# A change to a kernel

A Trainium2 kernel in raw Bass. Each change is traced through the code before it is run; then its result is given, and at the end why.

## The inputs

From the reference program:

~~~python
D_MODEL = 1024
BATCH = 1
SEQ = 512
DEPTH = 1
PLE_DIM = 256
ATTN_HEADS = 8
ATTN_KV_HEADS = 2
ATTN_HEAD_DIM = 64
ATTN_GROUPS = ATTN_HEADS // ATTN_KV_HEADS
WINDOW = 128
ATTN_BLOCK = 128
ROPE_THETA = 10000.0
DN_HEADS = 4
DN_HEAD_DIM = 128
DN_CONV = 4
DN_CHUNK = 64
D_FF = 4 * D_MODEL
EPS = 1e-6
ATTN_Q = ATTN_HEADS * ATTN_HEAD_DIM
ATTN_KV = ATTN_KV_HEADS * ATTN_HEAD_DIM
DN_W = DN_HEADS * DN_HEAD_DIM
MIX_WIDTH = ATTN_Q + DN_W
SPLIT_SIZES = (ATTN_Q, ATTN_KV, ATTN_KV, DN_W, DN_W, DN_W, DN_W, DN_HEADS, DN_HEADS)
D_IN = sum(SPLIT_SIZES)
CONV_CH = 3 * DN_W
RET_HEADS = 4
RET_DK = 128
RET_DV = 256
RET_CHUNK = 128
DIFF_HEADS = 4
DIFF_DK = 128
DIFF_DV = 256
Q_BLOCK = 128
N_GROUPS = 4
EXPERTS_PER_GROUP = 8
N_EXPERTS = 32
TOP_K = 2
D_EXPERT = 512
MOE_BLOCK = 128
RET_QK = 512
RET_V = 1024
DIFF_QK = 1024
DIFF_V = 1024
IN_OFFSETS = (512, 1024, 2048, 3072, 4096, 5120, 6144, 7168)
D_IN_2 = 8192
_drawn_inputs = setup_inputs
def setup_inputs(seed=0):
    out = dict(first_inputs(seed))
    for name, value in second_inputs(seed + 1).items():
        if name != "x":
            out[name + "_2"] = value
    return out
def setup_inputs(seed=0):
    import zlib
    import numpy as np
    out = dict(_drawn_inputs(seed))
    spreads = {}
    factors = {'sinks': 4.029,
     'norm_ple': 12.241,
     'lam_k2_2': 2.759,
     'diff_norm_2': 3.633,
     'b_router_expert_2': 3.697,
     'norm_final_2': 8.466,
     'b_router_group_2': 3.398}
    for name, (base, spread) in spreads.items():
        noise = np.random.default_rng([zlib.crc32(name.encode()), seed]).standard_normal(out[name].shape)
        drawn = base * np.exp(spread * noise) if base else spread * noise
        out[name] = __import__('jax').numpy.asarray(drawn.astype(out[name].dtype))
    for name, factor in factors.items():
        out[name] = (out[name] * factor).astype(out[name].dtype)
    return out
~~~

## The kernel

This version passes the check below. Parts that the changes do not touch are left out, as marked.

~~~python
from contextlib import ExitStack
import numpy as np
import concourse.bass as bass
from concourse import mybir
F32 = mybir.dt.float32
F32R = mybir.dt.float32r
I32 = mybir.dt.int32
ALU = mybir.AluOpType
ACT = mybir.ActivationFunctionType
AX = mybir.AxisListType.X
P = 128
D = 1024
# ... lines 13 to 29 left out
CHUNK = 2048
# ... lines 31 to 86 left out
def build(nc, IN, out):
    ctx = ExitStack()
    with ctx:
# ... lines 90 to 103 left out
        def place(name, at, shape, dtype=F32):
            n = int(np.prod(shape[1:]))
            assert at + n <= slab_floats, (name, at + n)
            names[name] = nc.alloc_sbuf_tensor_at(name, shape, dtype, offset=base + 4 * at)
            return names[name]
        o_raw = 0
        o_whi = o_raw + RAW * CHUNK
        o_wlo = o_whi + PAIR * CHUNK
        o_h = o_wlo + PAIR * CHUNK
# ... lines 113 to 117 left out
        raw = place("raw", o_raw, [P, RAW, CHUNK])
        whi = place("whi", o_whi, [P, PAIR, CHUNK], F32R)
        wlo = place("wlo", o_wlo, [P, PAIR, CHUNK], F32R)
# ... lines 121 to 150 left out
        def unit(w, c0, cols=T, rows=(4, 4), done=None, on=None):
            u, at, mine = len(unit_chunks), 0, []
            if done is None:
                where = on if on is not None else 1 - unit_side[-1] if unit_side else 0
                unit_nth.append(unit_side.count(where))
                unit_side.append(where)
            for i, r in enumerate(rows):
# ... lines 158 to 174 left out
        def split_chunk(pool, n):
# ... lines 176 to 182 left out
            nc.gpsimd.tensor_tensor(wlo[:, s, 0:w], raw[:, r, 0:w], whi[:, s, 0:w].bitcast(F32),
                                    ALU.subtract).then_inc(split_done, 1)
        def chunk_high(act, n):
# ... lines 186 to 190 left out
            nc.scalar.activation(whi[:, s, 0:w], raw[:, r, 0:w], ACT.Copy).then_inc(split_hi, 1)
        def chunk_low(dve, n):
# ... lines 193 to 195 left out
            nc.vector.tensor_tensor(wlo[:, s, 0:w], raw[:, r, 0:w], whi[:, s, 0:w].bitcast(F32), ALU.subtract).then_inc(split_done, 1)
# ... lines 197 to 205 left out
        def linear(pe, u, a, feature_major=True, ready=None, between=None, inside=(), only=None, free=None, by_tile=False, parts=None):
# ... lines 207 to 210 left out
            for i, n in enumerate(mine):
                _, rows, cols = chunks[n]
                if only is not None and i != only:
                    k0 += rows
                    continue
                if parts is None or k0:
# ... lines 217 to 219 left out
                if by_tile and k0 == 0:
                    assert feature_major and n != mine[-1] and not inside
                    for k in range(rows):
                        if parts is not None and k < rows - 1:
                            pe.wait_ge(parts, k + 1)
                        elif parts is not None:
                            pe.wait_ge(split_done, n + 1)
                        if ready is not None and ready[1] + k >= 0:
                            pe.wait_ge(ready[0], ready[1] + k + 1)
                        for m in range(4):
                            c = slice(m * P, m * P + P)
                            if k == 0 and nth(u) >= 1:
                                pe.wait_ge(lin_free[side(u)], 4 * nth(u) - 3 + m)
                            if k == 0 and free is not None and m in free:
# ... lines 234 to 236 left out
                    if between is not None:
# ... lines 238 to 240 left out
                for m in range(4):
                    c = slice(m * P, m * P + P)
                    if k0 == 0 and nth(u) >= 1:
                        pe.wait_ge(lin_free[side(u)], 4 * nth(u) - 3 + m)
                    if k0 == 0 and free is not None and m in free:
                        pe.wait_ge(*free[m])
                    for k in range(rows):
                        kk = k0 + k
                        if ready is not None and m == 0 and ready[1] + kk >= 0:
# ... lines 250 to 263 left out
                if k0 == 0 and between is not None:
                    between()
                k0 += rows
        def linear_tile(pe, u, a, m):
            hi, lo = a
            n, = unit_chunks[u]
            c = slice(m * P, m * P + P)
# ... lines 271 to 274 left out
            wh = whi[:, n % PAIR, 0:CHUNK].rearrange("p (k n) -> p k n", n=T)
            wl = wlo[:, n % PAIR, 0:CHUNK].rearrange("p (k n) -> p k n", n=T)
# ... lines 277 to 279 left out
        w_in = IN["w_in"][0]
# ... lines 281 to 289 left out
        w_o = IN["w_o"][0]
# ... lines 291 to 293 left out
        w_up, w_down = IN["w_up"][0], IN["w_down"][0]
# ... lines 295 to 301 left out
        for c in (0, T):
            U_proj.append(unit(IN["w_ple_proj"][0], c, rows=(2,)))
            U_gate.append(unit(IN["w_ple_gate"][0], c))
        ple_end = len(chunks)
        w2 = IN["w_in_2"][0]
# ... lines 307 to 311 left out
        for c in (0, T):
            U_gr.append(unit(w2, W_GR + c))
            U_ro.append(unit(IN["w_ret_o_2"][0], c))
# ... lines 315 to 329 left out
        for part in range(2):
            for i in range(2):
                at = part * 4 * P
                chunks.append((IN["w_diff_o_2"][0][at:at + 4 * P, T * i:T * i + T].rearrange("(k p) n -> p k n", p=P), 4, T))
                if part == 0:
# ... lines 335 to 338 left out
        U_out = [unit(IN["w_out_2"][0], c) for c in (0, T)]
# ... lines 340 to 357 left out
        def squares(act, i, ready, tiles=range(KT), by=None):
            for k in tiles:
# ... lines 360 to 362 left out
                nc.scalar.activation(norm_sq[:, k % 2, :], hT[:, k, :], ACT.Square,
                                     scale=D ** -0.5 if by is None else by[:, k:k + 1]).then_inc(nrm_sq, 1)
# ... lines 365 to 389 left out
        def scale_tiles(dve, gain, shift=None, halfway=None, early_low=None):
            at = 8 * n_split[0]
            n_split[0] += 1
            def low(k):
                dve.wait_ge(nrm_hi, at + k + 1)
                hi = xhi[:, k, :].bitcast(F32)
                if shift is None:
                    ins = nc.vector.tensor_tensor(xlo[:, k, :], norm_x[:, k % 2, :], hi, ALU.subtract)
                else:
                    ins = nc.vector.scalar_tensor_tensor(xlo[:, k, :], norm_x[:, k % 2, :], shift[:, k:k + 1], hi,
                                                         ALU.add, ALU.subtract)
                ins.then_inc(x_ready, 1)
            for k in range(KT):
                if k == 5 and halfway is not None:
# ... lines 404 to 408 left out
                if early_low is not None and k < 3:
                    early_low(k)
                    low(k)
                elif k >= 1 and not (early_low is not None and k == 3):
                    low(k - 1)
            low(KT - 1)
        def high_tiles(act, j, shift=None, after=None):
            for k in range(KT):
                if k == 3 and after is not None:
                    after()
                act.wait_ge(nrm_t, 8 * j + k + 1)
                if shift is None:
                    ins = nc.scalar.activation(xhi[:, k, :], norm_x[:, k % 2, :], ACT.Copy)
# ... lines 422 to 503 left out
        inv_l, inv_a, inv_t = (quad(n, o_c + 2048 * i) for i, n in enumerate(("inv_l", "inv_a", "inv_t")))
        kbg, v_beta, k_end, a_qk = (quad(n, o_c + 2048 * (3 + i)) for i, n in enumerate(("kbg", "v_beta", "k_end", "a_qk")))
# ... lines 506 to 536 left out
        def residual_tile(dve, u, r, m, norm=None, gain=None):
            dve.wait_ge(lin_full, 4 * u + m + 1)
            if gain is None:
# ... lines 540 to 544 left out
            if norm is not None and r >= 2:
# ... lines 546 to 551 left out
        def blocks_in(eng, which):
            for b in which:
                at = slice(B * b, B * b + B)
                eng.dma_start(low16[at], tri_l[at, :, at].rearrange("j q i -> q j i")).then_inc(l_in, 16)
        def blocks_back(eng, k, dst, done):
            for b in range(NB):
                at = slice(B * b, B * b + B)
# ... lines 559 to 579 left out
        def ada_load(act, s):
# ... lines 581 to 584 left out
            k, part = s // 6, s % 6
            act.dma_start(ada_w[s % 3][:], IN["w_ada_2"][0][k * P:k * P + P, part * D:part * D + D]).then_inc(ada_in[s % 3], 16)
        def ada_step(dve, s):
            if s >= ADA:
                return
            k, part = s // 6, s % 6
            dve.wait_ge(ada_in[s % 3], 16 * (s // 3 + 1))
            acc, c = ada_acc[:, part * D:part * D + D], vec[:, v_c + k:v_c + k + 1]
# ... lines 593 to 618 left out
        def fold_part(dve, part):
            dve.wait_ge(ada_done, ADA)
            if part:
                dve.wait_ge(fold_sum, part)
            nc.vector.transpose(fold_t[:], ada_acc[:, part * D:part * D + D]).then_inc(fold_turn, 1)
            dve.wait_ge(fold_turn, part + 1)
            nc.vector.tensor_reduce(fold[:, part * S32:part * S32 + S32], fold_t[:].rearrange("p (c q) -> p c q", q=S32),
# ... lines 626 to 637 left out
        def mod_out(dve, full, c0, n, at, scaled=None):
            dve.wait_ge(mod_full, 1)
            nc.vector.tensor_tensor(mod[:, c0:c0 + n], at, vec[:, v_bada + c0:v_bada + c0 + n], ALU.add).then_inc(mod_done, 1)
            if scaled is not None:
# ... lines 642 to 670 left out
        def rotary_dve(dve, u, x, first):
            low, high = slice(0, P // 2), slice(P // 2, P)
            for m in range(4):
                n = first + m
# ... lines 675 to 683 left out
        def tokens_out(act, u, dst):
            for m in range(4):
                act.wait_ge(lin_full, 4 * u + m + 1)
                nc.scalar.activation(dst[:, m, :], bank(u, m), ACT.Copy).then_inc(lin_free[side(u)], 1)
# ... lines 688 to 697 left out
        with phase() as block:
            @block.sync
            def _(sp):
                sp.dma_start(cbase[:], IN["k_base"][:, 0:4 * P]).then_inc(consts_in, 16)
                for t in range(TT):
                    sp.dma_start(x_tok[:, t, :], IN["x"][0, t * P:t * P + P, :]).then_inc(x_in[t], 16)
                stream_in(sp, PHASE["win"] - 6)
                sp.dma_start(a_log[:], IN["a_log"][0].partition_broadcast(P)).then_inc(ab_in, 16)
                sp.dma_start(dt_bias[:], IN["dt_bias"][0].partition_broadcast(P)).then_inc(ab_in, 16)
                sp.dma_start(c_attn[:], IN["k_attn"]).then_inc(attn_c, 16)
                sp.dma_start(sinks[:], IN["sinks"][0].partition_broadcast(P)).then_inc(sink_in, 16)
                sp.dma_start(c_delta[:, 0:P], IN["k_delta"][:, 0:P]).then_inc(d_c, 16)
                sp.dma_start(c_delta[:, P:], IN["k_delta"][:, (1 + FIRST) * P:]).then_inc(d_c, 16)
# ... lines 711 to 725 left out
                sp.dma_start(p_tok[:], IN["p"][0, 0].rearrange("(t p) n -> p t n", p=P)).then_inc(p_in, 16)
                stream_in(sp, ple_end)
                sp.wait_ge(ple_mul, KT)
                sp.dma_start(c_rot[:], IN["k_mix2"][:, 0:2 * P]).then_inc(rot_in, 16)
                sp.dma_start(inv_freq[:], IN["k_mix2"][:, 2 * P + RH * T:2 * P + RH * T + 8]).then_inc(rot_in, 16)
                sp.dma_start(pos_i[:], IN["positions_2"][0].partition_broadcast(P)).then_inc(pos_in, 16)
# ... lines 732 to 734 left out
                for h in range(RH):
                    if h >= 2:
                        sp.wait_ge(ret_mask, TT * (h - 1))
                    sp.dma_start(decay[:, h % 2, :], IN["k_mix2"][:, 2 * P + h * T:2 * P + h * T + T]).then_inc(decay_in[h % 2], 16)
# ... lines 739 to 745 left out
            def _(pool):
# ... lines 747 to 750 left out
                for k in range(4):
                    c = slice(k * T, k * T + T)
# ... lines 753 to 769 left out
            def _(pe):
# ... lines 771 to 790 left out
                for i, u in enumerate(U_dn):
# ... lines 792 to 809 left out
                for half, n in enumerate(kv_chunks):
# ... lines 811 to 820 left out
                    for t in range(TT):
                        c = slice(t * P, t * P + P)
# ... lines 823 to 851 left out
                def scores(i):
# ... lines 853 to 857 left out
                    for j in range(4):
                        h = 4 * g + j
                        r = slice(AHD * (h % 2), AHD * (h % 2) + AHD)
# ... lines 861 to 1069 left out
                for quarter, (ups, downs) in enumerate(U_mlp):
                    for i, u in enumerate(ups):
# ... lines 1072 to 1077 left out
                    for i, u in enumerate(downs):
# ... lines 1079 to 1144 left out
            def _(act):
                at = 0
                for name, n in vec_parts:
                    flat = IN[name]
# ... lines 1149 to 1152 left out
                act.dma_start(conv_rows[:], IN["conv_w"][0].rearrange("j (r c) -> (j r) c", c=P)).then_inc(vecs_in, 16)
# ... lines 1154 to 1164 left out
                for k in (6, 7):
                    act.wait_ge(turned, k + 1)
                    nc.scalar.activation(hT[:, k, :], ps[:, k, :], ACT.Copy).then_inc(first_act, 1)
                act.wait_ge(row_full, 1)
                nc.scalar.activation(norm_r[:], ps[:, 1, :], ACT.Copy).then_inc(row_out, 1)
# ... lines 1170 to 1178 left out
                for i, u in enumerate(U_dn):
# ... lines 1180 to 1186 left out
                for m in range(4):
                    act.wait_ge(lin_full, 4 * U_aq + m + 1)
                    nc.scalar.activation(qT[:, m, :], bank(U_aq, m), ACT.Copy).then_inc(lin_free[side(U_aq)], 1)
# ... lines 1190 to 1214 left out
                def probs_out(i):
                    for half in range(2):
# ... lines 1217 to 1219 left out
                        nc.scalar.activation(att_t[:, i % 2, 4 * half:4 * half + 4, :],
                                             ps[:, 4 + half, :].rearrange("p (a n) -> p a n", n=P), ACT.Copy).then_inc(turn_act, 1)
# ... lines 1222 to 1229 left out
                def high(i):
                    act.wait_ge(out_turn, i + 1)
                    nc.scalar.activation(att_slot(xhi, i), att_turned(i), ACT.Copy).then_inc(att_hi, 1)
# ... lines 1233 to 1248 left out
                for c in range(TT):
                    for i, (dst, col) in enumerate(((v_beta, beta[:, c, :]), (k_end, g_col[:, 2, c]))):
# ... lines 1251 to 1258 left out
                for q, (s, c) in enumerate(STEPS):
# ... lines 1260 to 1265 left out
                    nc.scalar.activation(work_a[:, c], heads(b + 3), ACT.Copy).then_inc(inv_copy, 1)
# ... lines 1267 to 1271 left out
                def head_high(c):
                    act.wait_ge(dn_gate, c + 1)
                    nc.scalar.activation(chunk_of(xhi[:, 4:8, :], c), dn_o[:, c % 2], ACT.Copy).then_inc(dn_hi, 1)
                for c in range(TT):
# ... lines 1276 to 1279 left out
                    nc.scalar.activation(fresh[:], heads(b + 1), ACT.Copy).then_inc(scan_fresh, 1)
# ... lines 1281 to 1305 left out
                for i, u in enumerate(mlp_units):
# ... lines 1307 to 1310 left out
                    if i == 15:
                        act.wait_ge(p_turned, 1)
                        act.wait_ge(fold_sum, 6)
                        nc.scalar.activation(p_hi[:], ps[:, 4 * side(LAST[0]):4 * side(LAST[0]) + 2, :], ACT.Copy).then_inc(p_split, 1)
# ... lines 1315 to 1332 left out
                for i in range(2):
                    for m in range(4):
# ... lines 1335 to 1337 left out
                        nc.scalar.activation(ple_p[:, m, :], bank(U_proj[i], m), ACT.Copy).then_inc(lin_free[side(U_proj[i])], 1)
# ... lines 1339 to 1373 left out
                for h in range(RH):
                    act.wait_ge(ret_value, h + 1)
                    nc.scalar.activation(ret_o[:, 2 * h:2 * h + 2, :], ps[:, 4:6, :], ACT.Copy).then_inc(ret_copy, 1)
# ... lines 1377 to 1381 left out
                    nc.scalar.activation(rq[:, h, :], ps[:, 6 + h % 2, :], ACT.Copy).then_inc(ret_ms, 1)
            @block.vector
            def _(dve):
# ... lines 1385 to 1393 left out
                def first_low(k):
                    c = slice(k * T, k * T + T)
                    dve.wait_ge(*((first_hi, k + 1) if k < 3 else (split_hi, 1)))
                    ins = nc.vector.tensor_tensor(wlo[:, 0, c], raw[:, 0, c], whi[:, 0, c].bitcast(F32), ALU.subtract)
# ... lines 1398 to 1408 left out
                nc.vector.tensor_tensor(wba_lo[:], wba[:], wba_hi[:].bitcast(F32), ALU.subtract).then_inc(ba_split, 1)
# ... lines 1410 to 1412 left out
                for i, u in enumerate(U_dn):
                    for n, tap in enumerate((3, 2, 1, 0)):
# ... lines 1415 to 1461 left out
                def shifted(i):
# ... lines 1463 to 1481 left out
                    nc.vector.tensor_tensor(gap, sinks[:, 4 * g:4 * g + 4], row_max, ALU.subtract).then_inc(soft.sem, 1)
# ... lines 1483 to 1505 left out
                def low(i):
                    dve.wait_ge(att_hi, i + 1)
                    nc.vector.tensor_tensor(att_slot(xlo, i), att_turned(i), att_slot(xhi, i).bitcast(F32),
                                            ALU.subtract).then_inc(att_lo, 1)
                def diffs(c):
                    dve.wait_ge(rows_pe, c + 1)
                    for h in range(GH):
                        ins = nc.vector.scalar_tensor_tensor(work_a[:, c, h], heads(c)[:, h], g_col[:, 0, c, h:h + 1], neg_t,
                                                             ALU.subtract, ALU.add)
                    ins.then_inc(diff_dve, 1)
                    nc.vector.tensor_tensor(g_col[:, 1, c], heads(c)[:, :, P - 1], g_col[:, 0, c], ALU.subtract).then_inc(end_dve, 1)
# ... lines 1517 to 1558 left out
                for i in range(1, B):
                    dve.wait_ge(sub_dve, 2 * i)
                    part = prod16[:, 0:i * i].rearrange("p (j k) -> p j k", k=i)
                    nc.vector.scalar_tensor_tensor(part, inv16[:, 0:i, 0:i], -1.0,
                                                   low16[:, 0:i, i].unsqueeze(1).to_broadcast([P, i, i]), ALU.mult, ALU.mult).then_inc(sub_dve, 1)
                    dve.wait_ge(sub_dve, 2 * i + 1)
                    ins = nc.vector.tensor_reduce(inv16[:, 0:i, i], part, AX, ALU.add)
# ... lines 1566 to 1586 left out
                for q, (s, c) in enumerate(STEPS):
# ... lines 1588 to 1591 left out
                    if s < LEVELS - 1:
                        nc.vector.tensor_tensor(inv_a[:, c], inv_a[:, c], heads(b), ALU.subtract)
                    nc.vector.tensor_tensor(inv_t[:, c], inv_t[:, c], heads(b + 1), ALU.subtract).then_inc(inv_sub, 1)
# ... lines 1595 to 1603 left out
                def head_low(c):
                    dve.wait_ge(dn_hi, c + 1)
                    nc.vector.tensor_tensor(chunk_of(xlo[:, 4:8, :], c), dn_o[:, c % 2], chunk_of(xhi[:, 4:8, :], c).bitcast(F32),
                                            ALU.subtract).then_inc(mix_ready, 1)
                for c in range(TT):
                    b = 4 * (c % 2)
                    if c:
                        dve.wait_ge(item_act, 2 * c + 1)
                        dve.wait_ge(scan_ks, c)
                        nc.vector.tensor_tensor(v_beta[:, c], v_beta[:, c], heads(b), ALU.subtract).then_inc(scan_res, 1)
# ... lines 1614 to 1631 left out
                def ple_low(k):
                    dve.wait_ge(ple_hi, k + 1)
                    nc.vector.scalar_tensor_tensor(ylo[:, k, :], hT[:, k, :], vec[:, v_ple + k:v_ple + k + 1], yhi[:, k, :].bitcast(F32),
                                                   ALU.mult, ALU.subtract).then_inc(ple_ready, 1)
                    if 1 <= k < KT - 1:
                        add_squares(dve, 2, k)
                def gain_low(k):
                    dve.wait_ge(gain_hi, k + 1)
                    nc.vector.scalar_tensor_tensor(ylo[:, k, :], hT[:, k, :], vec[:, v_mlp + k:v_mlp + k + 1], yhi[:, k, :].bitcast(F32),
                                                   ALU.mult, ALU.subtract).then_inc(gain_ready, 1)
# ... lines 1642 to 1652 left out
                for i, u in enumerate(mlp_units):
                    quarter, up = i // 4, i % 4
                    chunk_low(dve, mlp_first + 2 * i)
                    if i == 15:
                        dve.wait_ge(p_split, 1)
                        for k in range(2):
                            nc.vector.tensor_tensor(p_lo[:, k, :], bank(LAST[0], k), p_hi[:, k, :].bitcast(F32),
                                                    ALU.subtract).then_inc(p_split, 1)
# ... lines 1661 to 1667 left out
                    for m in range(4):
                        if up < 2:
# ... lines 1670 to 1676 left out
                            nc.vector.tensor_tensor(xlo[:, 4 * up + m, :], mlp_s[:, n % 4, :],
                                                    xhi[:, 4 * up + m, :].bitcast(F32), ALU.subtract).then_inc(mlp_ready, 1)
# ... lines 1679 to 1738 left out
                for part in TWO_PI:
                    own(nc.vector.scalar_tensor_tensor(r, turns, -float(part), r, ALU.mult, ALU.add))
# ... lines 1741 to 1775 left out
        def mix_act(act, gates, outs):
            for i, u in enumerate(gates):
# ... lines 1778 to 1782 left out
        fq, fk, fv = (place(n, o_ret + 2048 * i, [P, 4, T]) for i, n in enumerate(("fq", "fk", "fv")))
# ... lines 1784 to 1798 left out
        def dif_norm_dve(dve, half):
            dve.wait_ge(dif_inv, 2 * half + 2)
            for n in range(4):
# ... lines 1802 to 1807 left out
                nc.vector.tensor_tensor(ylo[:, g, :], dif_q[:, n % 2, :], yhi[:, g, :].bitcast(F32),
                                        ALU.subtract).then_inc(dif_lo, 1)
        def dif_norm_act(act, half):
# ... lines 1811 to 1814 left out
            for n in range(4):
                g = 4 * half + n
                act.wait_ge(dif_norm, g + 1)
                nc.scalar.activation(yhi[:, g, :], dif_q[:, n % 2, :], ACT.Copy).then_inc(dif_hi, 1)
# ... lines 1819 to 1880 left out
        x_res = place("x_res", o_xhi, [P, TT, D])
        hm_hi = place("hm_hi", o_yhi, [P, TT, D], F32R)
        hm_lo = place("hm_lo", o_ylo, [P, TT, D], F32R)
        member = place("member", o_arena + 4096, [P, TT, 2 * T], F32R)
        xs = place("xs", o_disp, [P, KT, MAIN_PAD])
        rt_in, rt_full, rt_rank, rt, rt_exp = (sem(n) for n in ("rt_in", "rt_full", "rt_rank", "rt", "rt_exp"))
        tok_full, tok_hi, tok_lo, res_done = (sem(n) for n in ("tok_full", "tok_hi", "tok_lo", "res_done"))
        member_one, member_two, xs_full, xs_done, xs_pad = (sem(n) for n in ("member_one", "member_two", "xs_full", "xs_done", "xs_pad"))
        n_rt = [0]
        mark = {}
        RANKS = A_OUT + 1
        SPREAD = (B_OUT + 1, B_OUT + 2, B_OUT + 3, A_OUT, A_OUT + 2, A_OUT + 3, B_OUT)
        TOKENS = (B_OUT, B_OUT + 1, B_OUT + 2, B_OUT + 3, A_OUT, A_OUT + 2, A_OUT + 3, B_OUT)
        def token_of(x, n):
            t, half = n % TT, n // TT
# ... lines 1896 to 1901 stand in the diff
        m_in = [sem(f"m_in{c}") for c in range(MS)]
        GATE_C, UP_C, DOWN_C = 0, 2, 4
        xt_hi = place("xt_hi", o_arena, [P, KT, P], F32R)
        xt_lo = place("xt_lo", o_arena + D, [P, KT, P], F32R)
        m_split, m_low, m_used, xt_h, xt_l = (sem(n) for n in ("m_split", "m_low", "m_used", "xt_h", "xt_l"))
        def by_row(x, k):
            return x.rearrange("p (k q) -> p k q", k=k)
# ... lines 1909 to 1921 stand in the diff
                sp.dma_start(h_hold, hT[:].rearrange("p k n -> p (k n)")).then_inc(h_kept, 16)
                stream_in(sp, ret_end)
                for half in range(2):
                    stream_in(sp, U_dif[half][1])
                stream_in(sp, out_end)
                sp.wait_ge(dif_value, RH)
                sp.dma_start(w_r[:, :, 0:NG], IN["w_router_group_2"][0].rearrange("(k p) n -> p k n", p=P)).then_inc(router_in, 16)
                sp.dma_start(w_r[:, :, NG:], IN["w_router_expert_2"][0].rearrange("(k p) n -> p k n", p=P)).then_inc(router_in, 16)
                sp.dma_start(b_r[:, 0:NG], IN["b_router_group_2"][0:1, :].partition_broadcast(P)).then_inc(router_in, 16)
                sp.dma_start(b_r[:, NG:], IN["b_router_expert_2"][0:1, :].partition_broadcast(P)).then_inc(router_in, 16)
                sp.wait_ge(mrg_mul, KT)
                sp.wait_ge(*unit_free(U_do[1], 3))
                sp.dma_start(hT[:].rearrange("p k n -> p (k n)"), h_hold).then_inc(h_back, 16)
                sp.wait_ge(mt_made, 1)
                sp.dma_start(mod_flat.rearrange("(j p) -> j p", p=P), mod_t[:]).then_inc(mt_out, 16)
                sp.wait_ge(mt_out, 16)
                for i in range(2):
                    sp.dma_start(mod_p[:, i, :].rearrange("p (h k) -> p h k", h=2),
                                 mod_flat[i * D:i * D + D].rearrange("(h q k) -> q h k", h=2, k=4)).then_inc(mp_in, 16)
# ... lines 1941 to 1948 stand in the diff
            @block.gpsimd
            def _(pool):
                for half in range(2):
                    stream_split(pool, U_dif[half][1])
                    pool.wait_ge(*dif.at("a", 8 * half + 7))
                stream_split(pool, out_end)
                pool.wait_ge(c_full, 1)
                pool.wait_ge(nrm_root, 6)
                nc.gpsimd.memset(xs[:, :, 2 * T:MAIN_PAD], 0.0).then_inc(xs_pad, 1)
            @block.vector
            def _(dve):
                def attention(half):
                    i0 = 8 * half
# ... lines 1962 to 1976 left out
                    for j, (hl, n) in enumerate(dif_units):
# ... lines 1978 to 1996 left out
                for n in range(KT):
# ... lines 1998 to 2004 left out
                    nc.vector.tensor_tensor(ylo[:, n, :], gate_f[:, n % 2, :], yhi[:, n, :].bitcast(F32),
                                            ALU.subtract).then_inc(y_ready, 1)
                nc.vector.tensor_tensor(lam_t[:, 0:2], vec[:, v_lam:v_lam + 4:2], vec[:, v_lam + 1:v_lam + 4:2], ALU.mult).then_inc(lam_dve, 1)
                nc.vector.tensor_scalar(lam_t[:, 6:8], vec[:, v_fn:v_fn + 2], 1.0 - LAMBDA_INIT, None, ALU.mult)
                for i, u in enumerate(U_ro):
# ... lines 2010 to 2016 left out
                nc.vector.tensor_tensor(lam_t[:, 4:5], lam_t[:, 3:4], lam_t[:, 2:3], ALU.subtract).then_inc(lam_dve, 1)
# ... lines 2018 to 2034 left out
                def merged_low(n):
                    dve.wait_ge(mrg_hi, n + 1)
                    nc.vector.tensor_tensor(xlo[:, n, :], merged[:, n, :], xhi[:, n, :].bitcast(F32), ALU.subtract).then_inc(mrg_ready, 1)
# ... lines 2038 to 2078 left out
                def token_low(n):
                    dve.wait_ge(tok_hi, n + 1)
                    v.scalar_tensor_tensor(token_of(hm_lo, n), by_feature(ps[:, TOKENS[n], :], 4), tok_scale[:, n % TT:n % TT + 1],
                                           token_of(hm_hi, n).bitcast(F32), ALU.mult, ALU.subtract).then_inc(tok_lo, 1)
# ... lines 2083 to 2099 left out
                step(v.tensor_tensor(r_a[:, :, 0:NG], group, wide(r_s[:, 0, :], NG), ALU.subtract))
# ... lines 2101 to 2108 left out
                mark["first"] = n_rt[0] - 1
                step(v.scalar_tensor_tensor(r_el[:, 1], hot_e[:, 0], NEG, r_el[:, 0], ALU.mult, ALU.add))
                step(v.tensor_reduce(r_s[:, 3, :], r_el[:, 1], AX, ALU.max))
                step(v.tensor_tensor(r_s[:, 4, :], r_s[:, 3, :], r_s[:, 2, :], ALU.subtract))
# ... lines 2113 to 2128 left out
                step(v.tensor_tensor(n_e[:, 5, :], n_e[:, 4, :], counts, ALU.subtract))
# ... lines 2130 to 2133 left out
                def member_first(t, half):
                    cols = slice(half * T, half * T + T)
                    v.tensor_scalar(member[:, t, cols], cols_row[:, cols], pos[:, 0, t:t + 1], None, ALU.is_equal).then_inc(member_one, 1)
                def member_second(t, half):
                    cols = slice(half * T, half * T + T)
# ... lines 2139 to 2155 left out
                step(v.tensor_tensor(n_e[:, 2, :], n_e[:, 1, :], n_e[:, 0, :], ALU.subtract))
# ... lines 2157 to 2173 left out
                step(v.scalar_tensor_tensor(n_e[:, 7, :], n_e[:, 2, :], float(NE - 1), idx_e, ALU.add, ALU.subtract))
                step(v.tensor_scalar(n_e[:, 7, :], n_e[:, 7, :], float(P), None, ALU.mult))
                step(v.scalar_tensor_tensor(over[:], ranks, float(P), n_e[:, 7, :].unsqueeze(1).to_broadcast([P, TT, NE]),
                                            ALU.is_ge, ALU.mult))
                mark["ranks"] = n_rt[0]
                step(v.tensor_tensor(slot[:], slot[:], over[:], ALU.add))
                chosen(slot[:], dest[:])
                step(v.tensor_reduce(p_col[:, 0:1], tri_strict, AX, ALU.add))
                step(v.tensor_scalar(p_col[:, 1:2], p_col[:, 0:1], -1.0, float(P - 1), ALU.mult, ALU.add))
                dve.wait_ge(rt_exp, 1)
                step(v.tensor_reduce(r_s[:, 0, :], r_a[:, :, 0:NG], AX, ALU.add))
                dve.wait_ge(rt_exp, 2)
                step(v.tensor_scalar(r_s[:, 5, :], r_s[:, 4, :], 1.0, None, ALU.add))
                step(v.tensor_tensor(r_s[:, 5, :], r_s[:, 5, :], r_s[:, 0, :], ALU.mult))
                step(v.reciprocal(weight[:, 0, :], r_s[:, 5, :]))
                v.tensor_tensor(weight[:, 1, :], weight[:, 0, :], r_s[:, 4, :], ALU.mult)
                for s in range(4):
                    dve.wait_ge(m_split, s + 1)
                    v.tensor_tensor(m_lo[s][:], m_raw[s][:], m_hi[s][:].bitcast(F32), ALU.subtract).then_inc(m_low, 1)
                dve.wait_ge(xt_h, 1)
                v.tensor_tensor(xt_lo[:], xs[:, :, 0:P], xt_hi[:].bitcast(F32), ALU.subtract).then_inc(xt_l, 1)
            @block.tensor
            def _(pe):
                def gate_piece(half, m, part):
                    n = gd_chunks[half][part]
                    pe.wait_ge(split_done, n + 1)
                    if part == 0:
                        if m < 2:
                            pe.wait_ge(*unit_free(U_dif[half][0][2], 0 if m == 0 else 2))
                        else:
                            pe.wait_ge(gd_out, 4 * half + (1 if m == 2 else 3))
                    wh = whi[:, n % PAIR, :].rearrange("p (k n) -> p k n", n=T)
                    wl = wlo[:, n % PAIR, :].rearrange("p (k n) -> p k n", n=T)
                    c = slice(m * P, m * P + P)
                    for k in range(4):
                        kk = 4 * part + k
                        last = three(ps[:, gate_bank(m), :], wh[:, k, c], wl[:, k, c], xhi[:, kk, :], xlo[:, kk, :], kk == 0, kk == KT - 1)
                    if part == 1:
# ... lines 2212 to 2356 left out
                for name in ("group", "first", "second", "gap", "hot"):
# ... lines 2358 to 2373 left out
                for d in range(2 * KT):
# ... lines 2375 to 2383 left out
                    for t in range(TT):
                        if f == 0:
                            pe.wait_ge(member_two, TT * half + t + 1)
                        for src in (hm_hi, hm_lo):
                            last = nc.tensor.matmul(ps[:, SPREAD[d % 7], :], src[:, t, f * P:f * P + P], member[:, t, half * T:half * T + T],
                                                    start=t == 0 and src is hm_hi, stop=t == TT - 1 and src is hm_lo)
                    last.then_inc(xs_full, 1)
            @block.scalar
            def _(act):
                def gate_out(half, m):
# ... lines 2394 to 2396 left out
                    nc.scalar.activation(gd_sig[:, 4 * half + m, :], ps[:, gate_bank(m), :], ACT.Copy).then_inc(gd_out, 1)
                def attention(half):
# ... lines 2399 to 2408 left out
                    def turned_copy(j):
# ... lines 2410 to 2413 left out
                        nc.scalar.activation(dif_t[:, 0:n + 1, n * P:n * P + P],
                                             ps[:, TURN, 0:(n + 1) * P].rearrange("p (k n) -> p k n", n=P), ACT.Copy).then_inc(dif_copy, 1)
                    def head_out(hl):
                        act.wait_ge(dif_value, h0 + hl + 1)
                        nc.scalar.activation(dif_o[half][:, 2 * hl:2 * hl + 2, :], ps[:, VALUE:VALUE + 2, :], ACT.Copy).then_inc(dif_out.sem, 1)
                        nc.scalar.activation(dif_q[:], ps[:, VALUE:VALUE + 2, :], ACT.Square).then_inc(dif_out.sem, 1)
                    def head_mean(hl):
# ... lines 2421 to 2423 left out
                        nc.scalar.activation(fq[:, hl, :], ps[:, VALUE, :], ACT.Copy).then_inc(dif_out.sem, 1)
# ... lines 2425 to 2446 left out
                for n in range(KT):
# ... lines 2448 to 2453 left out
                    nc.scalar.activation(yhi[:, n, :], gate_f[:, n % 2, :], ACT.Copy).then_inc(rg_hi, 1)
# ... lines 2455 to 2472 left out
                for n in range(KT):
                    act.wait_ge(*unit_free(U_do[n // 4], n % 4))
                    nc.scalar.activation(xhi[:, n, :], merged[:, n, :], ACT.Copy).then_inc(mrg_hi, 1)
                squares(act, 5, residual_done(U_out))
                def row_copy(n):
                    t, half = n % TT, n // TT
                    act.wait_ge(tok_full, n + 1)
                    nc.scalar.activation(x_res[:, t, half * T:half * T + T], ps[:, TOKENS[n], :], ACT.Copy).then_inc(res_done, 1)
# ... lines 2481 to 2489 left out
                    nc.scalar.activation(token_of(hm_hi, n), by_feature(ps[:, TOKENS[n], :], 4), ACT.Identity,
                                         scale=tok_scale[:, n % TT:n % TT + 1]).then_inc(tok_hi, 1)
                    if n == 3:
                        act.wait_ge(rt, mark["less"])
                        nc.scalar.activation(r_a[:, :, 0:NG], r_a[:, :, 0:NG], ACT.Exp).then_inc(rt_exp, 1)
                act.wait_ge(rt, mark["gap"])
                nc.scalar.activation(r_s[:, 4, :], r_s[:, 4, :], ACT.Exp).then_inc(rt_exp, 1)
                act.wait_ge(mp_in, 32)
                act.wait_ge(xs_pad, 1)
                for d in range(2 * KT):
                    half, f = d // KT, d % KT
                    act.wait_ge(xs_full, d + 1)
                    nc.scalar.activation(xs[:, f, half * T:half * T + T], ps[:, SPREAD[d % 7], :], ACT.Identity, bias=mod_p[:, 0, f:f + 1],
# ... lines 2503 to 2509 stand in the diff
                        nc.scalar.activation(xt_hi[:], xs[:, :, 0:P], ACT.Copy).then_inc(xt_h, 1)
        late_ctx.close()
        hid = place("hid", o_d, [P, DE])
        ht_hi = place("ht_hi", o_d + 512, [P, DE // P, P], F32R)
        ht_lo = place("ht_lo", o_d + 1024, [P, DE // P, P], F32R)
        y_out = place("y_out", o_d + 1536, [P, D])
        fin_s = place("fin_s", o_d + 2560, [P, 3, TT])
        w_slot = place("w_slot", o_d + 2760, [P, BLOCKS])
        t_hot = place("t_hot", o_yhi, [P, K2 * TT, P])
        t_val = place("t_val", o_yhi + K2 * TT * P, [P, K2 * TT, 2, BLOCKS])
        t_col = place("t_col", o_yhi + K2 * TT * (P + 2 * BLOCKS), [P, 3, K2 * TT])
        NONE = 4 * K2 * T
        tab_dve, tab_full, tab_made = (sem(n) for n in ("tab_dve", "tab_full", "tab_made"))
        row_set, y_free, gated, h_made = (sem(n) for n in ("row_set", "y_free", "gated", "h_made"))
# ... lines 2524 to 2528 left out
        def first_token(eng, b):
            return eng.value_load(table[0:1, bass.ds(b, 1)], min_val=0, max_val=2 * T)
        def seen(b, o):
            return 6 * b + (o + 1)
        def hidden_rows(b):
            return ps[:, b, :].rearrange("p (a q k) -> p a k q", a=2, k=2)
        y_got = place("y_got", o_raw, [P, TT, K2, D])
        fin_t = place("fin_t", o_raw + K2 * TT * D, [P, TT, D])
        g_row = place("g_row", o_raw + K2 * TT * D + TT * D, [P, 2, D])
        got = [sem(f"got{t}") for t in range(TT)]
        gain_in, g_full, fin_sq, fin_rstd, out_done = (sem(n) for n in ("gain_in", "g_full", "fin_sq", "fin_rstd", "out_done"))
        fin = Steps(sem("fin"), "sum", "gate", "add")
        fin_out, fin_inv = sem("fin_out"), sem("fin_inv")
        half_full = sem("half_full")
        with phase() as block:
# ... lines 2544 to 2563 stand in the diff
                with sp.Fori(2, NE) as b:
                    round_of(b, b, b - 1)
                n = blocks_count(sp)
# ... lines 2567 to 2582 stand in the diff
                for t in range(TT):
                    sp.dma_start(y_got[:, t], y_rows.rearrange("(k t p) d -> t p k d", k=K2, p=P)[t]).then_inc(got[t], 16)
                for t in range(TT):
                    sp.wait_ge(fin_out, t + 1)
                    sp.dma_start(out[0, t * P:t * P + P, :], fin_t[:, t, :]).then_inc(out_done, 16)
                sp.wait_ge(out_done, 16 * TT)
            @block.gpsimd
            def _(pool):
                def rows_stored(b):
                    nc.gpsimd.tensor_copy(row_at[:, 0:1], ridx[:, bass.ds(b, 1)]).then_inc(row_set, 1)
                    pool.wait_ge(row_set, b + 1)
                    pool.wait_ge(y_made, b + 2)
                    nc.gpsimd.tensor_tensor(p_col[:, 2:3], p_col[:, 0:1], p_col[:, 1:2], ALU.add)
                    nc.gpsimd.indirect_dma_start(y_rows, bass.IndirectOffsetOnAxis(ap=row_at[:, 0:1], axis=0), y_out[:], None,
# ... lines 2597 to 2608 left out
            def _(pe):
                def product(b, o, banks, lhs_hi, lhs_lo, part):
                    pe.wait_ge(m_low, seen(b, o))
                    s, rows = o % MS, CHUNK // (T * len(banks))
                    for k in range(rows):
                        kk = part * rows + k
                        for j, bk in enumerate(banks):
                            cols = slice((k * len(banks) + j) * T, (k * len(banks) + j) * T + T)
                            last = three(ps[:, bk, :], lhs_hi[:, kk, :], lhs_lo[:, kk, :], m_hi[s][:, cols],
                                         m_lo[s][:, cols], kk == 0, kk == 2 * rows - 1)
                    last.then_inc(m_used, 1)
# ... lines 2620 to 2654 left out
                product(n, -2, (LB, LB + 1), ht_hi, ht_lo, 0)
                pe.wait_ge(m_low, seen(n, -1))
                s, rows = (MS - 1) % MS, CHUNK // (2 * T)
                for j in range(2):
                    for r in range(rows):
                        cols = slice((2 * r + j) * T, (2 * r + j) * T + T)
                        last = three(ps[:, LB + j, :], ht_hi[:, rows + r, :], ht_lo[:, rows + r, :], m_hi[s][:, cols], m_lo[s][:, cols],
                                     False, r == rows - 1)
                    last.then_inc(half_full, 1)
                for k in range(KT):
                    last = nc.tensor.matmul(ps[:, k // 4, k % 4 * P:k % 4 * P + P], mod[:, 40 + k:41 + k].to_broadcast([P, P]), ident,
                                            start=True, stop=True)
                last.then_inc(g_full, 1)
            @block.scalar
# ... lines 2669 to 2675 stand in the diff
                    act.wait_ge(m_used, seen(b, up))
                    nc.scalar.activation(xt_hi[:], xs[:, :, bass.ds(start, P)], ACT.Copy).then_inc(xt_h, 1)
                def gate(b, o):
                    act.wait_ge(m_used, seen(b, o))
                    nc.scalar.activation(hid[:].rearrange("p (a k q) -> p a k q", a=2, k=2), hidden_rows(GATE), ACT.Silu).then_inc(gated, 1)
                def hidden_high(b):
                    act.wait_ge(h_turned, b)
                    nc.scalar.activation(ht_hi[:], ps[:, HT, :].rearrange("p (k n) -> p k n", n=P), ACT.Copy).then_inc(ht_h, 1)
                def rows_out(b, used):
                    act.wait_ge(m_used, used)
                    act.wait_ge(y_free, b + 1)
                    nc.scalar.activation(y_out[:], ps[:, YB:YB + 2, :].rearrange("p b n -> p (b n)"), ACT.Identity,
                                         scale=w_slot[:, bass.ds(b, 1)]).then_inc(y_made, 1)
                def round_of(b, up=-5):
# ... lines 2690 to 2696 left out
                    if up == -5:
                        rows_out(b - 2, seen(b - 1, 3))
# ... lines 2699 to 2716 left out
                rows_out(n - 2, seen(n - 1, 3))
                act.wait_ge(y_free, n)
                for j in range(2):
                    act.wait_ge(half_full, j + 1)
                    ins = nc.scalar.activation(y_out[:, j * T:j * T + T], ps[:, LB + j, :], ACT.Identity, scale=w_slot[:, bass.ds(n - 1, 1)])
                ins.then_inc(y_made, 1)
                nc.scalar.activation(fin_s[:, 1, 0:1], eps_col, ACT.Sqrt)
                act.wait_ge(g_full, 1)
                nc.scalar.activation(g_row[:, 0, :], ps[:, 0:2, :].rearrange("p b n -> p (b n)"), ACT.Copy).then_inc(g_full, 1)
                def token_squares(t):
                    act.wait_ge(*fin.at("add", t))
                    nc.scalar.activation(fin_t[:, t, :], x_res[:, t, :], ACT.Square, accum_out=fin_s[:, 0, t:t + 1]).then_inc(fin_sq, 1)
                for t in range(TT):
                    token_squares(t)
                    act.wait_ge(fin_sq, t + 1)
                    nc.scalar.activation(fin_s[:, 2, t:t + 1], fin_s[:, 0, t:t + 1], ACT.Sqrt, bias=eps_col, scale=1.0 / D).then_inc(fin_rstd, 1)
            @block.vector
            def _(dve):
                def low(b, o):
                    dve.wait_ge(m_split, seen(b, o))
                    s = o % MS
                    nc.vector.tensor_tensor(m_lo[s][:], m_raw[s][:], m_hi[s][:].bitcast(F32), ALU.subtract).then_inc(m_low, 1)
                def input_low(b):
                    start = first_token(dve, b)
                    dve.wait_ge(xt_h, b + 1)
                    nc.vector.tensor_tensor(xt_lo[:], xs[:, :, bass.ds(start, P)], xt_hi[:].bitcast(F32), ALU.subtract).then_inc(xt_l, 1)
                def hidden(b, up=-5):
                    dve.wait_ge(gated, b)
                    dve.wait_ge(m_used, seen(b, up))
                    hid_rows = hid[:].rearrange("p (a k q) -> p a k q", a=2, k=2)
                    nc.vector.tensor_tensor(hid_rows, hidden_rows(UP), hid_rows, ALU.mult).then_inc(h_made, 1)
                def hidden_low(b):
                    dve.wait_ge(ht_h, b)
                    nc.vector.tensor_tensor(ht_lo[:], ps[:, HT, :].rearrange("p (k n) -> p k n", n=P), ht_hi[:].bitcast(F32),
                                            ALU.subtract).then_inc(ht_l, 1)
                def own(n, ins):
                    ins.then_inc(tab_dve, 1)
                    dve.wait_ge(tab_dve, n)
# ... lines 2755 to 2836 left out
~~~

## The check

Each version is built for the chip and then run in the instruction-level simulator with its race detector on. The run must end, and the outputs must be finite and agree with the reference within bounds. A version can fail by a data race, a semaphore race, a deadlock, NaN or inf, wrong values, a read of memory that it has not written, or a refusal by the build. The simulator fills memory that was never written with NaN and refuses most reads of bytes that still belong to an earlier tile.

## Change 1, to the kernel above

~~~diff
--- before.py
+++ after.py
@@ -1896,6 +1896,7 @@
             return by_row(x[:, t, half * T:half * T + T], 4)
         MS = 6
         m_raw = [place(f"m_raw{c}", o_raw + c * CHUNK, [P, CHUNK]) for c in range(MS)]
+        m_pair = [place(f"m_pair{c}", o_raw + 2 * c * CHUNK, [P, 2, CHUNK]) for c in range(MS // 2)]
         m_lo = [place(f"m_lo{c}", o_raw + c * CHUNK, [P, CHUNK], F32R) for c in range(MS)]
         hi_at = (o_raw + MS * CHUNK, o_arena + 2048, o_h, o_h + 2048, o_arena + 4096, o_arena + 6144)
         m_hi = [place(f"m_hi{c}", hi_at[c], [P, CHUNK], F32R) for c in range(MS)]
@@ -1909,13 +1910,12 @@
         def by_feature(x, k):
             return x.rearrange("p (q k) -> p k q", k=k)
         def load_expert(sp, e, c, s):
-            which, part = c // 2, c % 2
+            which = c // 2
             name = ("w_exp_gate_2", "w_exp_up_2", "w_exp_down_2")[which]
             rows, cols = (4, DE) if which < 2 else (2, D)
             first = e if isinstance(e, int) else None
-            rows_of = slice(part * rows * P, (part + 1) * rows * P)
-            w = IN[name][0][first:first + 1, rows_of, :] if first is not None else IN[name][0][bass.ds(e, 1), rows_of, :]
-            sp.dma_start(m_raw[s][:], w.rearrange("e (p k) n -> p (e k n)", p=P)).then_inc(m_in[s], 16)
+            w = IN[name][0][first:first + 1] if first is not None else IN[name][0][bass.ds(e, 1)]
+            sp.dma_start(m_pair[s // 2][:], w.rearrange("e (h p k) n -> p (e h) (k n)", h=2, p=P)).then_inc(m_in[s], 16)
         with phase() as block:
             @block.sync
             def _(sp):
@@ -1941,8 +1941,8 @@
                 sp.wait_ge(lin_full, 4 * (U_out[1] + 1))
                 sp.dma_start(c_moe[:, 0:EPG + NE], IN["k_moe"][:, 0:EPG + NE]).then_inc(rt_in, 16)
                 sp.dma_start(cols_row, IN["k_moe"][:, EPG + NE:]).then_inc(rt_in, 16)
-                for s, (e, c) in enumerate(((0, GATE_C), (0, GATE_C + 1), (0, UP_C), (0, UP_C + 1), (1, GATE_C), (1, GATE_C + 1))):
-                    load_expert(sp, e, c, s)
+                for s, (e, c) in enumerate(((0, GATE_C), (0, UP_C), (1, GATE_C))):
+                    load_expert(sp, e, c, 2 * s)
                 sp.wait_ge(xs_done, 1)
                 for s in late_sems:
                     sp.sem_clear(s)
@@ -2503,7 +2503,7 @@
                                          scale=mod_p[:, 1, f:f + 1]).then_inc(xs_done, 1)
                     if d in (1, 3, 5, 7):
                         s = d // 2
-                        act.wait_ge(m_in[s], 16)
+                        act.wait_ge(m_in[s // 2 * 2], 16)
                         nc.scalar.activation(m_hi[s][:], m_raw[s][:], ACT.Copy).then_inc(m_split, 1)
                     if d == KT:
                         act.wait_ge(xs_done, KT)
@@ -2544,20 +2544,15 @@
             @block.sync
             def _(sp):
                 def load(e, c, b, o):
-                    sp.wait_ge(m_used, seen(b, o - 6))
+                    sp.wait_ge(m_used, seen(b, o - 5))
                     load_expert(sp, e, c, o % MS)
                 def first_round():
-                    for i in range(2):
-                        load(1, UP_C + i, 1, i)
-                    for i in range(2):
-                        load(0, DOWN_C + i, 1, 2 + i)
+                    load(1, UP_C, 1, 0)
+                    load(0, DOWN_C, 1, 2)
                 def round_of(b, e, before):
-                    for i in range(2):
-                        load(e, GATE_C + i, b, i - 2)
-                    for i in range(2):
-                        load(e, UP_C + i, b, i)
-                    for i in range(2):
-                        load(before, DOWN_C + i, b, 2 + i)
+                    load(e, GATE_C, b, -2)
+                    load(e, UP_C, b, 0)
+                    load(before, DOWN_C, b, 2)
                 def over_expert(b):
                     return sp.value_load(table[0:1, bass.ds(b + (T_E - NE), 1)], min_val=0, max_val=NE - 1)
                 first_round()
@@ -2567,16 +2562,12 @@
                 with sp.Fori(NE, BLOCKS) as b:
                     with sp.If(b < n):
                         e = over_expert(b)
-                        for i in range(2):
-                            load(e, GATE_C + i, b, i - 2)
-                        for i in range(2):
-                            load(e, UP_C + i, b, i)
+                        load(e, GATE_C, b, -2)
+                        load(e, UP_C, b, 0)
                         before = sp.value_load(table[0:1, bass.ds(b + (T_L - NE), 1)], min_val=0, max_val=NE - 1)
-                        for i in range(2):
-                            load(before, DOWN_C + i, b, 2 + i)
+                        load(before, DOWN_C, b, 2)
                 final = sp.value_load(table[0:1, bass.ds(n + (T_L - NE), 1)], min_val=0, max_val=NE - 1)
-                for i in range(2):
-                    load(final, DOWN_C + i, n, i - 2)
+                load(final, DOWN_C, n, -2)
                 sp.wait_ge(m_used, seen(n, -3))
                 sp.dma_start(g_row[:, 1, :], IN["norm_final_2"].unsqueeze(0).partition_broadcast(P)).then_inc(gain_in, 16)
                 sp.wait_ge(y_stored, n * 16)
@@ -2669,7 +2660,7 @@
             def _(act):
                 def high(b, o, landed):
                     s = o % MS
-                    act.wait_ge(m_in[s], landed)
+                    act.wait_ge(m_in[s // 2 * 2], landed)
                     nc.scalar.activation(m_hi[s][:], m_raw[s][:], ACT.Copy).then_inc(m_split, 1)
                 def input_high(b, up):
                     start = first_token(act, b)
~~~

### Trace

1. Hunks in order.
- New views `m_pair0..2`, each `[P, 2, CHUNK]`, over `m_raw`.
- `load_expert`: one DMA per pair of halves, increment on `m_in[s]`.
- Late phase, sync: six starting loads become three, at slots 0, 2, 4.
- Late phase, scalar: the wait moves to `m_in[s // 2 * 2]`.
- Last phase, sync: `load` waits `seen(b, o - 5)` instead of `o - 6`. The first round, the general round, the overflow round and the final load each use one call per pair.
- Last phase, scalar: `high` waits on `m_in[s // 2 * 2]`.

2. Bytes of the views. `m_pair[c]` starts at `o_raw + 2*c*2048` floats and holds 4096 floats per partition. Pair 0 is floats 0..4095, which is `m_raw[0]` and `m_raw[1]`; pair 1 is slots 2 and 3; pair 2 is slots 4 and 5, ending at 12288. `m_hi[0]` starts at `o_raw + MS * CHUNK`, also 12288, so nothing spills. No space is added: `place` allocates at a fixed offset. Index 0 of the middle dim is the even slot, index 1 the odd.

3. Does the DMA put the same weights in each slot? For gate and up, the expert has 1024 rows of 512. The old part took rows `part*512 + 4p + k`. The new pattern `(h p k)` with h=2, p=128 gives k=4 and row `512h + 4p + k`. The pair (k n) is 4*512 = 2048 floats. For down, 512 rows of 1024: k=2, row `256h + 2p + k`, against the old `part*2*128 + 2p + k`; (k n) is 2048. Identical placement.
Can (e h) be one dim? e has size 1, and its stride 1024*512 = 524288 equals twice the h stride 262144; for down 2*262144 is again 524288. (k n) is contiguous because k steps one row of n. The source is [128, 2, 2048], the destination [128, 2, 2048].

4. DMA legality. Partitions come from dim 0 of the SBUF side; the later dim steps 2048 floats inside the partition's allocated 4096. The last dim is contiguous. Both outer dims are 128, so by the Trainium skill's DMA page k = 16. About 256 runs of 8 KiB over 16 engines is 16 per engine, far from 65,535. No cast: `m_pair` and the weights are F32. The access closes as legal.

5. Starting loads. The list is (0,gate)→slot 0, (0,up)→2, (1,gate)→4. Old: slots 0,1 gate, 2,3 up, 4,5 gate of expert 1. Same contents. The preceding `sp.wait_ge(lin_full, 4 * (U_out[1] + 1))` still stands before all of them, and the union of bytes written is unchanged. Previously the six loads also followed one another without waits, so no later release is being skipped.
Scalar in the late phase: s=0 and 1 wait `m_in[0] >= 16`, s=2 and 3 wait `m_in[2] >= 16`. A full 16 means every byte of the pair landed. The reads of `m_raw[1]` and `m_raw[3]` are therefore covered.

6. Slot reuse. `seen(b,o)` is 6b+o+1. Call 6b+o the chunk j. Load of pair (j, j+1) overwrites slots last used by j-6 and j-5. It must wait for m_used >= (j-5)+1 = j-4. New code: `seen(b, o-5)` = 6b+o-4 = j-4. Correct.
First trip, b=1, o=0: j=6, wait 2, chunks 0 and 1 consumed. Then o=2: wait 4. Middle, b=5, o=-2: j=28, wait 24, chunks 22 and 23 consumed. Final, block n, o=-2: wait 6n-6, chunks 6n-8 and 6n-7 consumed.
Are the other readers of the slot covered? `product` waits `m_low`, vector's `low` waits `m_split`, and that follows scalar's read. A matmul completion on chunk j-5 hence follows both, and also the reads of `m_lo`, which shares the bytes. `m_used` increments from the matmul itself, and matmuls complete in program order.

7. Does a count disagree with `landed`? Old: each slot received 16 once per six chunks. Now the even semaphore receives 16 once per six chunks. Slots 0,1: 16 at the start, 32 after b=1, 16(b+1) in round b. Slots 2,3: the same. Slots 4,5: 16 at the start, which is b=1's gate, then 16b. Final load: 16n on `m_in[4]`. The two members of each pair always had equal counts, so a `landed` right for the odd slot before is right on the even semaphore. The calls to `high` are in left-out lines, but their values must obey this count in the passing code.

8. Semaphore race: could the odd slot's wait be met by a later load, or could two loads share `m_in[4]` in flight? The next load on that semaphore waits for the odd chunk's `m_used`, which follows scalar's `high` of that odd chunk, and `high` follows its wait. So one load is in flight per semaphore, as the skill's DMA page asks, and every wait is passed before the next increment. `m_in[1]`, `m_in[3]`, `m_in[5]` are neither raised nor waited in the printed lines.

9. Deadlock: load j now needs chunk j-5 consumed, where it needed only j-6. Scalar's `high(j)` may stand before something that PE needs for j-5. Since loads start at even o, j-5 is always a second half (o = -1, 1 or 3). It accumulates with `part * rows + k` into the same banks as the first half, and reads the same `xt` or `ht`. Its first half j-6 was already required, so those operands and banks are ready.
Its own needs are `m_split` and `m_low` for j-5. Scalar issued `high(j-5)` earlier. Example: `high(b, 2)` now needs chunk (b,-3), the second down half of block b-2. `rows_out(b - 2, seen(b - 1, 3))` waits for just that chunk, and `y_free` is needed for writing `y_out`, not for this product. Example: `high(b, 0)` needs (b,-5), the second up half, the same value that `hidden` waits for.
A cycle would need vector or PE to put, between the two halves, an op waiting on scalar work placed after `high(j)`. The round bodies of scalar, vector and PE are left out, so this remains unproved; the printed pieces suggest none.

10. Sync's own order. For the loads it waits only for `m_used`, in increasing order: for b=2, 6+2+... gives 12-2-4 = 6, then 8, then 10, after 2 and 4 in the first round. Each needs chunks at most j-5, all loaded earlier: before the load of j=10, chunks 0..9 are issued and 5 is the latest needed. In the overflow loop the second value load keeps its position between up and down. No cycle through sync alone.

11. The tail. After the final load, `sp.wait_ge(m_used, seen(n, -3))` is unchanged, and `y_got` covers floats 0..8191, slots 0 to 3. The final pair sits in slots 4 and 5, outside it. `fin_t` at 8192..12287 lies over slots 4 and 5; its first writer is scalar's printed `token_squares`, and its order against the last products, through `half_full` or later, is untouched. The last load's contents: down h=0 to slot 4, h=1 to slot 5, which PE reads through `(MS - 1) % MS` = 5 for the second half.

12. Weighing. Placement, counts, reuse and semaphores all close. The riskiest new access is the write of the odd slot by the pair DMA, closed by `sp.wait_ge(m_used, seen(b, o - 5))`. The only residue is the one-chunk-later prefetch in unprinted round bodies. The forecast is that the version passes.

Verdict before the run: it passes the check (chance of passing: 90 in 100).

### Result

The version read memory that it had not written, or went out of bounds.

~~~text
RuntimeError: Attempt to read data for sbuf tensor m_raw0_7479 (id: 153) accessed memory that's potentially conflicting with
  - m_pair0_7485 (line 107, 
~~~

## Trying a fix

The message, cut after "line 107,", says that a read through `m_raw0_7479` (id 153) touched memory conflicting with `m_pair0_7485`. Line 107 is the allocation in `place`. Change 1 placed `m_pair` as separate tensors over the same bytes and made `load_expert` write `m_pair[s // 2][:]`, while scalar's `m_hi[s]` copy and vector's `m_lo[s]` subtraction still read `m_raw[s][:]`. After the first load, floats 0 to 4095 from `o_raw` belong to `m_pair0`; `m_raw0` was never written. The semaphore wait orders the bytes but does not transfer them. The repair must give load and readers one tensor. Defining every `m_raw[s]` as half `s % 2` of `m_pair[s // 2]` mends all six slots and both phases while the paired DMA stays.

~~~diff
--- before.py
+++ after.py
@@ -1896,6 +1896,6 @@
             return by_row(x[:, t, half * T:half * T + T], 4)
         MS = 6
-        m_raw = [place(f"m_raw{c}", o_raw + c * CHUNK, [P, CHUNK]) for c in range(MS)]
         m_pair = [place(f"m_pair{c}", o_raw + 2 * c * CHUNK, [P, 2, CHUNK]) for c in range(MS // 2)]
+        m_raw = [m_pair[c // 2][:, c % 2, :] for c in range(MS)]
         m_lo = [place(f"m_lo{c}", o_raw + c * CHUNK, [P, CHUNK], F32R) for c in range(MS)]
         hi_at = (o_raw + MS * CHUNK, o_arena + 2048, o_h, o_h + 2048, o_arena + 4096, o_arena + 6144)
~~~

Each reader now names the tensor that the DMA wrote, at the same addresses and with shape `[P, CHUNK]`. `m_lo[s]` still takes over only its own half after that half is read, so the other half should stay with `m_pair` if ownership is kept by byte. The risks are an ownership test for whole tensors, a left-out use that needs `m_raw` as a tensor handle, and the unproved order in the unprinted round bodies. No space or count changes. Chance of passing: 77 in 100.

The patched version passed the check.

The run confirms the cause, and the pair DMAs and shifted waits pass in the simulator; the patched version was not run on a chip. The patch only quiets the check: addresses, instructions and waits are those of the failing version. It gives nothing up, and no other place needs mending. The pass also answers the first risk. In the late phase vector's loop writes `m_lo[0]` and later, in its own program order, reads `m_raw[1]`. That read was not refused, so the write over one half of `m_pair[0]` did not take the other half from it.

## Why change 1 failed

The deciding rule is the check's own: bytes written through one tensor may not, in most reads, be read through another placed over them. Before the change the load, the split and the subtraction all used `m_raw[s]`, and that shared name protected them. The Trainium skill's page on SBUF describes an operand as a start address with step and count pairs, with no tensor name in it. By that and the printed waits, the failing version would read the landed weights on a chip. For the calls to `high`, whose `landed` values are in left-out lines, this rests on the simulator's pass of the patched version, which has the same waits.

The trace in hindsight. Step 2 went wrong. It treated `m_pair` as a view and checked only the bytes. Step 5 then closed with "The reads of `m_raw[1]` and `m_raw[3]` are therefore covered" on the strength of the semaphore, never asking under which tensor the bytes were written. The printed `place`, the changed `load_expert`, the reads of `m_raw` and the check's rule on earlier tiles were enough.

Step 12 repeated the error by naming slot reuse as the riskiest access.

The recounts hold: row placement in step 3, the `seen` arithmetic in steps 6, 9 and 10, and the semaphore totals in step 7. The patched version leaves the load and wait lines as they were, and its pass agrees with them in the simulator. The possible cycle that step 9 left unproved did not occur there.

To carry over. When a change writes a buffer through a newly placed tensor over the same bytes, check that every read of those bytes, until they are written through another tensor, goes through that tensor or a slice of it. Matching addresses and a full semaphore wait do not satisfy this checker.
